# A change to a kernel

A Trainium2 kernel in raw Bass. Each change is traced through the code before it is run; then its result is given, and at the end why.

## The inputs

From the reference program:

~~~python
D_MODEL = 1024
BATCH = 1
SEQ = 256
DEPTH = 1
CHUNK = 64
D_CONV = D_MODEL
CONV_WIDTH = 31
SSM_EXPAND = 2
D_INNER = SSM_EXPAND * D_MODEL
HEAD_DIM = 64
N_SSM_HEADS = D_INNER // HEAD_DIM
D_STATE = 128
N_GROUPS = 4
SSM_CONV_WIDTH = 4
D_XBC = D_INNER + 2 * N_GROUPS * D_STATE
D_FF = ((8 * D_MODEL // 3 + 255) // 256) * 256
IN_COLS = 2 * D_CONV + D_INNER + D_XBC + N_SSM_HEADS + 2 * D_MODEL
NORM_EPS = 1e-6
LN_EPS = 1e-5
DEPTH_2 = 2
N_MIXERS = 2
A_HEADS = 8
A_DK = 128
A_DV = 128
A_CONV = 5
A_W = A_HEADS * A_DK
A_VW = A_HEADS * A_DV
A_CONV_CH = 2 * A_W + A_VW
A_IN = 2 * A_W + 2 * A_VW + 4 * A_HEADS
B_HEADS = 4
B_DK = 128
B_DV = 256
B_RANK = 16
B_TAU = 16.0
B_KW = B_HEADS * B_DK
B_VW = B_HEADS * B_DV
B_IN = 2 * B_KW + 2 * B_VW + 2 * B_RANK
D_FF_2 = 4 * D_MODEL
DEEPNORM_ALPHA = (2 * DEPTH_2) ** 0.25
DEEPNORM_BETA = (8 * DEPTH_2) ** -0.25
RMS_EPS = 1e-6
N_A_LAYERS = (DEPTH_2 + 1) // 2
N_B_LAYERS = DEPTH_2 // 2
F32 = jnp.float32
def setup_inputs(seed=0):
    out = dict(first_inputs(seed))
    for name, value in second_inputs(seed + 1).items():
        if name != "x":
            out[name + "_2"] = value
    return out
def setup_inputs(seed=0):
    import zlib
    import numpy as np
    out = dict(_drawn_inputs(seed))
    spreads = {}
    factors = {'b_ada_mix': 5.066,
     'conv_dw_b': 8.0,
     'conv_ln_w': 3.951,
     'conv_ln_b': 8.0,
     'ssm_conv_b': 8.0,
     'd_skip': 8.0,
     'ssm_norm_w': 2.867,
     'b_ada_ffn': 4.08,
     'a_norm_g_2': 8.0,
     'b_gate_b_2': 5.967,
     'b_norm_g_2': 8.0}
    for name, (base, spread) in spreads.items():
        noise = np.random.default_rng([zlib.crc32(name.encode()), seed]).standard_normal(out[name].shape)
        drawn = base * np.exp(spread * noise) if base else spread * noise
        out[name] = __import__('jax').numpy.asarray(drawn.astype(out[name].dtype))
    for name, factor in factors.items():
        out[name] = (out[name] * factor).astype(out[name].dtype)
    return out
~~~

## The kernel

This version passes the check below. Parts that the changes do not touch are left out, as marked.

~~~python
import math
from contextlib import ExitStack
import concourse.bass as bass
from concourse import mybir
F32 = mybir.dt.float32
F32R = mybir.dt.float32r
I32 = mybir.dt.int32
ALU = mybir.AluOpType
ACT = mybir.ActivationFunctionType
P = 128
T = 256
NT = T // P
D = 1024
DT = D // P
KT = 8
COLS = 256
D_INNER = 2048
NH = 32
NG = 4
# ... lines 20 to 23 left out
CW = 31
# ... lines 25 to 33 left out
class Chain:
    def __init__(self, eng, sem):
        self.eng, self.sem, self.n, self.off = eng, sem, 0, 0
    def link(self, ins):
        self.tick(ins)
        self.wait()
# ... lines 40 to 42 left out
    def wait(self, back=0):
        self.eng.wait_ge(self.sem, self.n - back + self.off)
    def loop(self, j, per, times):
        self.start, self.per, self.times = self.n, per, times
        self.off = j * per
    def done(self):
        assert self.n - self.start == self.per, (self.n - self.start, self.per)
        self.n, self.off = self.start + self.per * self.times, 0
class Section:
    def __init__(self, name, src, nb, kts=(KT,), lo="vector"):
        self.name, self.src, self.nb, self.kts = name, src, nb, list(kts)
# ... lines 54 to 56 left out
def program(nc, a, out):
# ... lines 58 to 63 left out
    w_in = a["w_in"][0]
    a_in = a["a_w_in_2"][0]
    b_in = a["b_w_in_2"][0]
    OFF_Z, OFF_XBC = 2 * D, 2 * D + D_INNER
    OFF_DT = OFF_XBC + D_INNER + 2 * NG * P
    OFF_G = OFF_DT + NH
    A_QKV, A_Z = 3 * D, 3 * D
    A_BA = A_Z + D
    B_QK, B_V, B_R = D, D, 2 * D
    B_GL = 3 * D
    SECS = [
        Section("conv_b", cols(w_in, D), 4),
        Section("conv_a", cols(w_in, 0), 4),
        Section("xbc", cols(w_in, OFF_XBC), 12, lo="gpsimd"),
        Section("z", cols(w_in, OFF_Z), 8, lo="gpsimd"),
        Section("g", cols(w_in, OFF_G), 8, lo="gpsimd"),
        Section("conv_out", cols(a["w_conv_out"][0], 0), 4),
        Section("ssm_out", a["w_ssm_out"][0], 8, (8, 8)),
        Section("w_out", cols(a["w_out"][0], 0), 4, lo="gpsimd"),
        Section("ffn_in", pairs(a["w_ffn_in"][0], 0, D_FF), 22),
        Section("ffn_down", a["w_ffn_down"][0], 16, FF_CHUNKS),
        Section("a_qkv", cols(a_in, 0), 12, lo="gpsimd"),
        Section("a_z", cols(a_in, A_Z), 4, lo="gpsimd"),
# ... lines 87 to 89 left out
        Section("b_qk", cols(b_in, 0), 4),
        Section("b_v", cols(b_in, B_V), 4),
        Section("b_r", cols(b_in, B_R), 4),
# ... lines 93 to 96 left out
    SEC = {s.name: s for s in SECS}
    for k in ("conv_b", "conv_a", "xbc", "z", "g", "conv_out", "ssm_out", "w_out", "ffn_in", "a_qkv"):
        SEC[k].flat = True
    ADA_PLAN = {"conv_b": (1, 1, 1, 1), "conv_a": (1, 1, 1, 1), "ssm_out": (0, 1, 1, 1, 1, 0, 0, 0),
                "ffn_in": (0, 1, 0, 1, 0, 1, 0, 1) + (0,) * 14}
    ADA_FIRST = [("w_ada_mix", b) for b in range(8)]
    ADA_REST = [("w_ada_ffn", b) for b in range(8)] + [("w_ada_mix", b) for b in range(8, 12)] + \
        [("w_ada_ffn", b) for b in range(8, 12)]
    order = [("ada", n) for n in range(len(ADA_FIRST))]
    w = t = o = 0
    before = None
    for s in SECS:
        s.pos, s.ada = [], []
        s.g0, s.w0, s.t0, s.o0 = len(order), w, t, o
        s.ahead = before is not None and before.lo == s.lo
        if before:
            before.next = s
        for b in range(s.nb):
# ... lines 115 to 117 left out
            for _ in range(ADA_PLAN.get(s.name, (0,) * s.nb)[b]):
                s.ada[b].append(sum(k == "ada" for k, _ in order))
                order.append(("ada", s.ada[b][-1]))
        w, t, o = w + s.nb, t + 2 * s.nb, o + 2 * s.nb // s.chunks
        before = s
# ... lines 123 to 130 stand in the diff
        assert b_.flat or not any(a_.ada[-4:])
    def place(s, b, u):
        return s.pos[b] if s.flat else s.g0 + u
    def kt_of(s, u):
        return s.kts[u % s.chunks]
    def over_blocks(eng, s, body, chain=None, per=0):
        if s.flat:
            for b in range(s.nb):
                body(b, b % 4, b == s.nb - 1, b // 4)
            return
        turns = (s.nb - 1) // 4
        if turns:
            with eng.Fori(0, turns) as j:
                if chain:
                    chain.loop(j, per, turns)
                for u in range(4):
                    body(4 * j + u, u, False, j)
                if chain:
                    chain.done()
        for b in range(4 * turns, s.nb):
            body(b, b % 4, b == s.nb - 1, turns)
    with ExitStack() as ctx:
# ... lines 153 to 158 left out
        def sem(name):
            return ctx.enter_context(nc.semaphore(name))
# ... lines 161 to 167 left out
        maskf = at("maskf", 96, [P, 3 * P])
# ... lines 169 to 171 left out
        ident = at("ident", 101, [P, P])
        ones = maskf[:, P:2 * P]
        par = at("par", 102, [P, 768])
# ... lines 175 to 182 left out
        dtb = small("dtb", 2 * NH)
        gab = small("gab", 64)
        dtt = small("dtt", 2 * NH)
        dat = small("dat", 2 * NH)
        spt = [small(f"spt{i}", 64) for i in range(4)]
        dsk = small("dsk", 32 + 16)
        AR = 108
        def ar(name, tile, shape, dt=F32):
            return at(name, AR + tile, shape, dt)
        UP = ar("UP", 0, [P, DT, T + CW - 1])
# ... lines 193 to 201 left out
        DATH = ar("DATH", 21, [P, 2 * NH], F32R)
        DATL = ar("DATL", 21.25, [P, 2 * NH], F32R)
        NEG = ar("NEG", 94, [P, P])
        ADA2A = ar("ADA2A", 78, [P, 2 * D])
        ES = ar("ES", 84, [P, 4, 3 * P])
        CT = ar("CT", 38, [P, DT, T])
        ADAG = ar("ADAG", 54, [P, D])
# ... lines 209 to 214 stand in the diff
        NR = ar("NR", 96, [P, 2, T])
        HIDH = ar("HIDH", 0, [P, 32, T], F32R)
        HIDL = ar("HIDL", 32, [P, 32, T], F32R)
# ... lines 218 to 220 left out
        pm = psum("pm", [P, 4, 512])
        landed = [sem(f"landed{i}") for i in range(4)]
        raw_used = sem("raw_used")
        ada_used = sem("ada_used")
        hi_ready = sem("hi_ready")
# ... lines 226 to 235 stand in the diff
                                                   ("xc", "mean", "sq", "sum", "std", "t", "hh", "hl"))
        ln_ok, full_ok, conv_ok, o_ok = sem("ln_ok"), sem("full_ok"), sem("conv_ok"), sem("o_ok")
        evac_a = sem("evac_a")
# ... lines 239 to 241 left out
        rows, prow = [], {}
        def param(name, ap, n):
            prow[name] = sum(r[1] for r in rows)
# ... lines 245 to 251 stand in the diff
        param("conv_ln_w", vec(a["conv_ln_w"][0]), 8)
        param("conv_ln_b", vec(a["conv_ln_b"][0]), 8)
        param("conv_dw_b", vec(a["conv_dw_b"][0]), 8)
        param("ssm_conv_b", vec(a["ssm_conv_b"][0]), 24)
        param("ssm_norm_w", vec(a["ssm_norm_w"][0]), 16)
        param("norm_ffn_w", vec(a["norm_ffn_w"][0]), 8)
        param("final_norm_w", vec(a["final_norm_w"]), 8)
        param("ssm_conv_w", a["ssm_conv_w"][0].rearrange("w (t p) -> (w t) p", p=P), SW * 24)
        param("conv_dw_w", a["conv_dw_w"][0].rearrange("w (t p) -> (w t) p", p=P), CW * DT)
        param("a_conv", a["a_conv_2"][0].rearrange("w (t p) -> (w t) p", p=P), AW * 24)
        param("a_norm_g", a["a_norm_g_2"], 1)
        param("b_norm_g", vec(a["b_norm_g_2"][0]), 2)
        for k in ("ln1_g", "ln1_b", "ln2_g", "ln2_b"):
            param(k, a[k + "_2"].rearrange("l (t p) -> (l t) p", p=P), 16)
        NPAR = sum(n for _, n in rows)
        NPT = -(-NPAR // P)
        assert NPT <= 6
        def pc(name, i, n=1):
            return par[:, ds(i + prow[name], n)]
        pieces, r0 = [], 0
        for ap, n in rows:
            done = 0
            while done < n:
                m = min(n - done, P - (r0 + done) % P)
                pieces.append((ap[done:done + m, :], (r0 + done) % P, (r0 + done) // P, m))
                done += m
            r0 += n
        def bcast(v, n):
            return bass.AP(tensor=v.tensor, offset=v.offset, ap=[[0, P], [1, n]])
        def ada_src(name, b):
            w = a[name][0].rearrange("(k p) c -> p k c", p=P)
            if b < 8:
                return w[:, b, 0:2 * D]
# ... lines 285 to 291 stand in the diff
                elif gb >= 4:
                    kind, n = order[gb - 4]
                    if kind == "w":
                        sp.wait_ge(raw_used, 2 * (n + 1))
                    else:
                        sp.wait_ge(ada_used, n + 1)
            def load_ada(n):
                name, b = (ADA_FIRST + ADA_REST)[n]
                gb = ADA_AT[n]
                slot_free(gb, None)
                dst = raw[:, gb % 4].rearrange("p k c -> p (k c)")
# ... lines 303 to 310 stand in the diff
                k = kt_of(s, u)
                if s.name == "ffn_in":
                    src = s.src(2 * j + u // 2, u % 2)
                elif s.chunks == 1:
                    src = s.src(b)
                else:
                    pair = 2 * j + u // 2 if s.chunks == 2 else j
                    k0 = sum(s.kts[:u % s.chunks])
                    src = s.src.rearrange("(k p) c -> p k c", p=P)[:, k0:k0 + k, ds(pair * COLS, COLS)]
# ... lines 320 to 327 stand in the diff
            eng.wait_ge(landed[gb % 4], 16 * (gb // 4 + 1) + (0 if s.flat else 4 * (b - u)))
        def split_hi(act, s, b, u, h):
            k = kt_of(s, u)
            if h == 0:
                landed_wait(act, s, b, u)
            tt = 2 * b + s.t0 + h
            act.wait_ge(w_used, tt + 1)
            act.activation(whi[:, (s.t0 + 2 * u + h) % 4, 0:k], raw[:, place(s, b, u) % 4, 0:k, h * P:h * P + P],
                           ACT.Copy).then_inc(hi_ready, 1)
        def split_lo(v, s, b, u, h):
            k = kt_of(s, u)
            slot = (s.t0 + 2 * u + h) % 4
            if h == 0:
                landed_wait(v, s, b, u)
            v.wait_ge(w_used, 2 * b + s.t0 + h + 1)
            v.wait_ge(hi_ready, 2 * b + s.t0 + h + 1)
            v.tensor_tensor(wlo[:, slot, 0:k], raw[:, place(s, b, u) % 4, 0:k, h * P:h * P + P],
                            whi[:, slot, 0:k].bitcast(F32), ALU.subtract).then_inc(raw_used, 1)
        def split_section(eng, split, s, evac, chain=None, per=0, extra=None):
            ahead = s.hi_ahead if split is split_hi else s.lo_done
            next_ahead = s.next and s.next.name != "ffn_in" and (split is split_hi or s.next.ahead)
            if split and not ahead:
                if split is split_lo:
# ... lines 351 to 353 left out
            def body(b, u, last, j):
                for h in range(2):
                    if split and not last:
# ... lines 357 to 364 left out
            over_blocks(eng, s, body, chain, per)
# ... lines 366 to 375 left out
        def pe_first(pe, s, rhs, ready, b, u, j):
            hi_part, lo_part = ready
            for h in range(2):
                pe.wait_ge(hi_ready, 2 * b + s.t0 + h + 1)
                pe.wait_ge(raw_used, 2 * (b + s.w0) + h + 1)
                if s.name == "ffn_in":
                    pe.wait_ge(evac_a, 2 * (2 * j + u // 2) + EV["ffn_in"] + h - 1)
# ... lines 383 to 398 left out
        def pe_section(pe, s, rhs, tok_major=False, free=None, ready=None, after=None):
            pe.wait_ge(acc_free, s.o0 + 4)
            block_ = pe_block(pe, s, rhs, tok_major, free, ready)
            def body(b, u, last, j):
                block_(b, u, last, j)
                if after:
                    after(b)
            over_blocks(pe, s, body)
        def pe_block(pe, s, rhs, tok_major=False, free=None, ready=None):
            def body(b, u, last, j, only=(0, 1)):
# ... lines 409 to 462 left out
        norm_list = [("mix", 0, X), ("conv", 1, ACC), ("ffn", 0, X), ("final", 0, X), ("ln1_0", 1, X), ("ln2_0", 1, X),
                     ("ln1_1", 1, X), ("ln2_1", 1, X)]
        NORM = {}
        for n, (name, mean, src) in enumerate(norm_list):
            NORM[name] = (n, mean, sum(m for _, m, _ in norm_list[:n]), src)
        HN = {"mix": 0, "ffn": 1, "final": 2, "gdn": 3, "ln1_0": 4, "ln2_0": 5, "gla": 6, "ln1_1": 7, "ln2_1": 8}
        FULL = {"mix": 0, "final": 1, "ln1_0": 2, "ln2_0": 3, "ln1_1": 4}
        BEFORE = {"ffn": "w_out", "final": "ffn_down", "ln1_0": "a_out", "ln2_0": "mlp2_0", "ln1_1": "b_out",
                  "ln2_1": "mlp2_1"}
        def src_ready(eng, name, k):
            if name == "mix":
# ... lines 474 to 478 left out
        def norm_pe(pe, name):
            n, mean, nm, src = NORM[name]
            if mean:
                for k in range(DT):
                    src_ready(pe, name, k)
                    m = pe.matmul(pm[:, 0, 0:T], ones, src[:, k], start=k == 0, stop=k == DT - 1)
                m.then_inc(n_mean, 1)
            sq = SQ[name]
            for k in range(DT):
                pe.wait_ge(n_sq, 8 * n + k + 1)
                m = pe.matmul(pm[:, 1, 0:T], ones, sq[:, k], start=k == 0, stop=k == DT - 1)
            m.then_inc(n_sum, 1)
        def norm_act(act, name, shift, dst=None, between=None):
            n, mean, nm, src = NORM[name]
            sq = SQ[name]
            act.preload_act_table_set("natural_log_exp_and_others")
            for k in range(DT):
                if mean:
                    act.wait_ge(n_xc, 8 * nm + k + 1)
                else:
                    src_ready(act, name, k)
                act.activation(sq[:, k], src[:, k], ACT.Square).then_inc(n_sq, 1)
            act.wait_ge(n_sum, n + 1)
            inv_sqrt(act, NR[:, 1], pm[:, 1, 0:T], D, 1 if mean else 0, n_std)
            if between:
                between()
            for k in range(DT):
                act.wait_ge(n_t, 8 * n + k + 1)
                if name == "conv":
                    act.activation(H[:, k], sq[:, k], ACT.Silu, bias=shift(k)).then_inc(u_s, 1)
                    act.wait_ge(u_s, k + 1)
                    act.activation(UH[:, k], H[:, k], ACT.Copy).then_inc(u_hi, 1)
                else:
                    d_ = (HH if dst is None else dst)[:, k]
                    if shift is None:
                        act.activation(d_, sq[:, k], ACT.Copy).then_inc(n_hh, 1)
                    else:
                        act.activation(d_, sq[:, k], ACT.Identity, bias=shift(k)).then_inc(n_hh, 1)
# ... lines 517 to 522 left out
        def norm_dve(v, name, scale, shift, between=None):
            n, mean, nm, src = NORM[name]
            sq = SQ[name]
            if mean:
                v.wait_ge(n_mean, nm + 1)
                for k in range(DT):
                    v.scalar_tensor_tensor(src[:, k], pm[:, 0, 0:T], -1.0 / D, src[:, k], ALU.mult, ALU.add)\
                     .then_inc(n_xc, 1)
            v.wait_ge(n_std, n + 1)
            for k in range(DT):
                v.scalar_tensor_tensor(sq[:, k], src[:, k], scale(k), NR[:, 1], ALU.mult, ALU.mult).then_inc(n_t, 1)
            if name == "ln2_1":
                return
            if between:
                between()
            for k in range(DT):
                if name == "conv":
                    v.wait_ge(u_hi, k + 1)
                    v.tensor_tensor(UL[:, k], H[:, k], UH[:, k].bitcast(F32), ALU.subtract).then_inc(u_lo, 1)
                    continue
                v.wait_ge(n_hh, 8 * HN[name] + k + 1)
                if shift is None:
                    v.tensor_tensor(HL[:, k], sq[:, k], HH[:, k].bitcast(F32), ALU.subtract).then_inc(n_hl, 1)
                else:
                    v.scalar_tensor_tensor(HL[:, k], sq[:, k], shift(k), HH[:, k].bitcast(F32), ALU.add, ALU.subtract)\
                     .then_inc(n_hl, 1)
# ... lines 549 to 554 left out
        def mod_col(i):
            return lambda k: MOD[:, i + k:i + k + 1]
        def par_col(name, i=0):
            return lambda k: pc(name, i + k)
        SQX = ar("SQX", 72, [P, DT, T])
        SQ = {name: SQX for name in NORM}
        SQ["mix"], SQ["conv"] = ACC, CT
# ... lines 562 to 599 left out
        KQ = ar("KQ", 54, [P, 4, 2, T])
        W67 = ar("W67", 64, [P, 2, 2, 2 * P], F32R)
        SS = [ar(f"SS{u}", 68 + 2 * u, [P, NT, T]) for u in range(2)]
        W05 = ar("W05", 84, [P, 3, 2, 2 * P], F32R)
# ... lines 604 to 613 stand in the diff
        u_s, u_hi, u_lo = sem("u_s"), sem("u_hi"), sem("u_lo")
        xbc_ok = sem("xbc_ok")
        xs_t, xs_ok, cb_p, cb_ok = sem("xs_t"), sem("xs_ok"), sem("cb_p"), sem("cb_ok")
        seg_p, e_ok, m_ok, y_p, y_ok = (sem(k) for k in ("seg_p", "e_ok", "m_ok", "y_p", "y_ok"))
# ... lines 618 to 643 left out
        cs = small("cs", 8)
        cum = small("cum", 2 * NH)
# ... lines 646 to 648 left out
        EV = {"xbc": 0, "ffn_in": 24, "a_qkv": 46, "mlp1_0": 70, "mlp1_1": 102}
# ... lines 650 to 663 left out
        def ffn_in_pe(pe):
            s = SEC["ffn_in"]
            def free(b, u, h, j):
                m = 2 * j + u // 2
                if u % 2 == 0:
                    pe.wait_ge(evac_a, 2 * m + EV["ffn_in"] + h - 1)
                else:
                    pe.wait_ge(acc_free, 4 * m + s.o0 + 2 * h + 2)
            def rest_sums3(b):
                if b == 10:
                    pe.wait_ge(rest_part, 3)
                    pe.wait_ge(mod1_ok, 1)
                    for i in range(8):
                        m = pe.matmul(pm[:, 3, i:i + 1], ADAG[:, i * P:i * P + P], ones[:, 0:1], start=True, stop=True)
                    m.then_inc(rest_sum, 1)
            pe_section(pe, s, hrhs, free=free, after=rest_sums3, ready=(lambda k: pe.wait_ge(n_hh, 8 * HN["ffn"] + k + 1),
                                                                lambda k: pe.wait_ge(n_hl, 8 * HN["ffn"] + k + 1)))
        @block.gpsimd
        def _(pool):
            c = Chain(pool, gchain)
            c.link(pool.memset(ident[:], 0.0))
            c.link(pool.affine_select(out=ident[:].bitcast(F32R), in_=ident[:], compare_op=ALU.not_equal, fill=1.0, base=0,
# ... lines 686 to 690 left out
            for m in (maskf, maskb, slo, suo):
                c.link(pool.memset(m[:], 1.0))
            tri(maskf[:, 0:P], -1, 1, 0)
            tri(maskf[:, 2 * P:], -1, 1, 0)
# ... lines 695 to 698 left out
            c.link(pool.memset(NEG[:], -1e30))
            tri(NEG[:], 1, -1, -1)
            pool.nop().then_inc(masks, 1)
# ... lines 702 to 707 stand in the diff
            lo_section(SEC["g"])
            pool.wait_ge(ylo, 16)
            for lv in range(7):
# ... lines 711 to 741 left out
            c.link(pool.memset(glt[NH:NH + 1, :], 1.0))
# ... lines 743 to 759 left out
            for tk, sides in enumerate(((slo[:, 0:P], maskb[:, P:2 * P]), (maskf[:, 0:P], suo[:, 0:P]))):
# ... lines 761 to 763 left out
            pool.nop().then_inc(w_ok, 1)
            norm_pool(pool, "ln2_0", par_col("ln2_b"), X)
            norm_pool(pool, "ln1_1", par_col("ln1_b", 8), X)
# ... lines 767 to 788 stand in the diff
            def conv_b(b, u, h, j):
                tile_done(act, SEC["conv_b"], b, h)
                act.activation(G[:, ds(2 * b + h, 1)], acc[:, out_slot(SEC["conv_b"], u, h), 0:T], ACT.Sigmoid)\
                   .then_inc(acc_free, 1)
            split_section(act, split_hi, SEC["conv_b"], conv_b)
            def a_more(b):
                if b == 0:
                    act.preload_act_table_set("natural_log_exp_and_others")
                    act.wait_ge(dt_in, 16 * 8)
                    act.activation(dtb[:, NH:], dtb[:, NH:], ACT.Exp).then_inc(ez, 1)
                    act.activation(gab[:, 16:32], gab[:, 16:32], ACT.Exp).then_inc(ez, 1)
# ... lines 800 to 802 left out
            split_section(act, split_hi, SEC["conv_a"], None, extra=a_more)
            def conv_first(s, dst, w, bias):
                def evac(b, u, h, j):
                    tile_done(act, s, b, h)
                    act.activation(dst[:, ds(2 * b + h, 1)], acc[:, out_slot(s, u, h), 0:T], ACT.Identity,
                                   scale=pc(w[0], 2 * b + h + w[1]), bias=pc(bias, 2 * b + h) if bias else 0.0)\
# ... lines 809 to 814 left out
            split_section(act, split_hi, SEC["xbc"], conv_first(SEC["xbc"], XBC, ("ssm_conv_w", 3 * 24), "ssm_conv_b"),
# ... lines 816 to 822 left out
            def xbc_silu(quad):
                act.wait_ge(acc_free, SEC["xbc"].o0 + 4 + 4 * quad + 4)
                act.activation(XBC[:, 4 * quad:4 * quad + 4], XBC[:, 4 * quad:4 * quad + 4], ACT.Silu).then_inc(xbc_ok, 1)
# ... lines 826 to 849 left out
            split_section(act, split_hi, SEC["z"], table_evac(SEC["z"], Z, ACT.Silu), extra=z_more)
            def decay(q):
                for u in range(2):
# ... lines 853 to 855 left out
                    act.activation(pm[:, u, T:3 * P], pm[:, u, T:3 * P], ACT.Exp, bias=cum[:, NH + h:NH + h + 1])\
# ... lines 857 to 864 left out
            act.preload_act_table_set("natural_log_exp_and_others")
# ... lines 866 to 868 left out
            for q in range(16):
                b = q // 2 + 1
                split_hi(act, SEC["g"] if b < 8 else SEC["conv_out"], b % 8, b % 4, q % 2)
# ... lines 872 to 887 left out
                if q == 14:
                    for k in range(DT):
                        act.wait_ge(n_t, 8 * NORM["conv"][0] + k + 1)
                        act.activation(CT[:, k], CT[:, k], ACT.Silu, bias=pc("conv_ln_b", k)).then_inc(u_s, 1)
# ... lines 892 to 896 left out
            def conv_more(b):
                if b == 0:
                    y_square(3)
                    act.activation(G[:, 0:8], G[:, 0:8], ACT.Sigmoid).then_inc(cg_ok, 1)
                    act.preload_act_table_set("natural_log_exp_and_others")
# ... lines 902 to 904 left out
                elif b == 2:
                    act.wait_ge(w_used, SEC["conv_out"].t0 + 4)
                    for k in range(16):
                        if k % 4 == 0:
                            act.wait_ge(yn, k // 4 + 1)
                        act.activation(YH[:, k], XBC[:, k], ACT.Copy, scale=pc("ssm_norm_w", k)).then_inc(yhi, 1)
                    act.activation(G[:, 8:16], G[:, 8:16], ACT.Sigmoid).then_inc(sgate_ok, 1)
            split_section(act, split_hi, SEC["conv_out"], None, extra=conv_more)
# ... lines 913 to 917 left out
            split_section(act, split_hi, SEC["ssm_out"], None, extra=merged_hi)
# ... lines 919 to 921 left out
            split_section(act, split_hi, SEC["w_out"], None)
            def ffn_hi():
                for h in range(2):
                    split_hi(act, SEC["ffn_in"], 0, 0, h)
                act.wait_ge(mod_ok, 1)
            norm_act(act, "ffn", mod_col(24), between=ffn_hi)
            def ffn_gate(b, u, h, j):
                if u % 2 == 0:
                    tile_done(act, SEC["ffn_in"], b, h)
                    q = (u // 2) * 2 + h
                    act.wait_ge(acc_free, 2 * b + SEC["ffn_in"].o0 + 2 * h - 2)
                    act.activation(TMP[:, q], acc[:, out_slot(SEC["ffn_in"], u, h), 0:T], ACT.Silu)\
# ... lines 934 to 937 left out
            def qkv_first(b, u, h, j):
                s = SEC["a_qkv"]
                tile_done(act, s, b, h)
                act.activation(QKV[:, 2 * b + h], acc[:, out_slot(s, u, h), 0:T], ACT.Copy,
                               scale=pc("a_conv", 2 * b + h + 2 * 24)).then_inc(evac_a, 1)
            def qkv_silu(b):
                act.wait_ge(acc_free, SEC["a_qkv"].o0 + 4 + 2 * b + 2)
                act.activation(QKV[:, 2 * b:2 * b + 2], QKV[:, 2 * b:2 * b + 2], ACT.Silu).then_inc(qkv_ok, 2)
# ... lines 946 to 1014 left out
            for g in range(2):
# ... lines 1016 to 1036 left out
                for u in range(2):
                    act.wait_ge(vna_ok, 2 * g + u + 1)
                    for hh, h in enumerate(heads(2 * g + u)):
# ... lines 1040 to 1051 left out
            for h in range(2):
                split_hi(act, SEC["a_out"], 0, 0, h)
            for u in range(2):
                head_hi(2 + u)
            split_section(act, split_hi, SEC["a_out"], None)
            norm_act(act, "ln1_0", par_col("ln1_b"))
            def mlp(k):
# ... lines 1059 to 1066 left out
                split_section(act, split_hi, s, relu)
                split_section(act, split_hi, SEC[f"mlp2_{k}"], None)
                norm_act(act, f"ln2_{k}", par_col("ln2_b", 8 * k), X if k else None)
            mlp(0)
            act.wait_ge(gz, 1)
            for d in range(2):
                act.dma_start(gw[16 * d:16 * d + 16, d, :], a["b_gate_w2_2"][0, d]).then_inc(gw_in, 16)
                act.dma_start(gw[NH:NH + 1, d, :], a["b_gate_b_2"][0, d:d + 1]).then_inc(gw_in, 16)
# ... lines 1075 to 1092 left out
            def qk_more(b):
                if b == 1:
                    act.wait_ge(gl_p, 1)
                    act.activation(glt[0:NH], pm[0:NH, 3, 0:T], ACT.Copy).then_inc(gl_ok, 1)
                elif b == 3:
                    act.preload_act_table_set("natural_log_exp_and_others")
# ... lines 1099 to 1106 left out
            split_section(act, split_hi, SEC["b_qk"], b_qk, extra=qk_more)
            split_section(act, split_hi, SEC["b_v"], b_v, extra=v_more)
            split_section(act, split_hi, SEC["b_r"], table_evac(SEC["b_r"], RG, ACT.Silu))
# ... lines 1110 to 1120 left out
            act.preload_act_table_set("natural_log_exp_and_others")
# ... lines 1122 to 1139 left out
            split_section(act, split_hi, SEC["b_out"], None)
            norm_act(act, "ln1_1", par_col("ln1_b", 8))
# ... lines 1142 to 1146 left out
                act.wait_ge(ot_ok, 2 * tk + 2)
                act.dma_start(out[0].rearrange("(t p) d -> p t d", p=P)[:, tk], XOUT[:, tk]).then_inc(out_sem, 16)
        @block.vector
        def _(v):
# ... lines 1151 to 1161 stand in the diff
                    ins = v.tensor_scalar(dst, src, cs[:, k:k + 1], None, ALU.mult)
                else:
                    ins = v.scalar_tensor_tensor(dst, src, cs[:, k:k + 1], dst, ALU.mult, ALU.add)
                if free:
                    ins.then_inc(ada_used, 1)
                else:
                    c.link(ins)
            for n, (name, b) in enumerate(ADA_FIRST):
                v.wait_ge(landed[n % 4], 16 * (n // 4 + 1))
# ... lines 1171 to 1188 stand in the diff
                gb = ADA_AT[n8]
                v.wait_ge(landed[gb % 4], 16 * (gb // 4 + 1))
                v.wait_ge(ada_used, n8)
                r = raw[:, gb % 4].rearrange("p k c -> p (k c)")
# ... lines 1193 to 1198 left out
            def b_more(b):
                for n in SEC["conv_b"].ada[b]:
                    ada_rest(n - 8)
            split_section(v, split_lo, SEC["conv_b"], None, extra=b_more)
            def conv_a(b, u, h, j):
                tile_done(v, SEC["conv_a"], b, h)
                v.tensor_tensor(UP[:, ds(2 * b + h, 1), CW - 1:], acc[:, out_slot(SEC["conv_a"], u, h), 0:T],
# ... lines 1206 to 1222 left out
            def steps():
                v.wait_ge(dt_p, 1)
                v.wait_ge(dt_in, 16 * 8)
                for tk in range(NT):
                    c.link(v.tensor_tensor(spt[0][:, tk * NH:tk * NH + NH], pm[:, 2, tk * NH:tk * NH + NH],
                                           dtb[:, 0:NH], ALU.add))
                c.link(v.scalar_tensor_tensor(spt[1][:], spt[0][:], -1.0, spt[0][:], ALU.mult, ALU.max))
                v.nop().then_inc(sp_x, 1)
            def log_decays():
                v.wait_ge(ez, 1)
                for tk in range(NT):
                    c.link(v.scalar_tensor_tensor(dat[:, tk * NH:tk * NH + NH], dtt[:, tk * NH:tk * NH + NH], -1.0,
                                                  dtb[:, NH:], ALU.mult, ALU.mult))
# ... lines 1236 to 1238 left out
                c.link(v.tensor_copy(dsk[0:64, NH:], dsk[0:64, 0:NH:2]))
                c.link(v.tensor_copy(dsk[64:P, NH:], dsk[64:P, 1:NH:2]))
                v.nop().then_inc(dat_ok, 1)
            def a_more(b):
                if b == 0:
                    steps()
                elif b == 2:
                    softplus(0, spt[0][:, 0:2 * NH], dtt[:])
# ... lines 1247 to 1251 left out
            split_section(v, split_lo, SEC["conv_a"], conv_a, extra=a_more)
            v.wait_ge(ada_used, 8 + 8)
            v.nop().then_inc(rest_part, 1)
            TAPS = [(i, w_) for tiles in ((0, 1, 2, 3), (4, 5), (6, 7)) for w_ in range(CW) for i in tiles]
            tapped, sums, late = {}, {}, []
            def taps(n):
                for _ in range(min(n, len(TAPS))):
                    i, w_ = TAPS.pop(0)
                    src, at_ = UP[:, i, w_:w_ + T], slice(i % 2 * T, i % 2 * T + T)
                    sum_ = acc[:, 2, at_] if late else pm[:, i // 2 % 2, at_]
                    wt = pc("conv_dw_w", i + w_ * DT)
                    if w_ == 0:
# ... lines 1264 to 1266 left out
                        c.tick(v.tensor_scalar(sum_, src, wt, pc("conv_dw_b", i), ALU.mult, ALU.add))
                    else:
                        c.wait(c.n - tapped[i])
                        c.tick(v.scalar_tensor_tensor(ACC[:, i] if w_ == CW - 1 else sum_, src, wt, sums.get(i, sum_),
                                                      ALU.mult, ALU.add))
                    tapped[i], sums[i] = c.n, sum_
            def conv_rest(s, dst, w, shifts):
                def evac(b, u, h, j):
# ... lines 1275 to 1277 left out
                    for n, (tap, sh) in enumerate(shifts):
# ... lines 1279 to 1281 left out
                        ins = v.scalar_tensor_tensor(d_, x_, pc(w, i + 24 * tap), d_, ALU.mult, ALU.add)
# ... lines 1283 to 1290 left out
            def xbc_more(b):
                taps(2)
                if b == 3:
                    v.wait_ge(cum_p, 1)
                    v.wait_ge(lnd_ok, 1)
                    v.tensor_tensor(cum[:], dtt[:], pm[:, 2, 0:2 * NH], ALU.subtract).then_inc(bias_ok, 1)
                    v.wait_ge(rest_sum, 1)
                    c.link(v.tensor_tensor(MOD[:, 24:40], pm[:, 3, 0:16], pc("b_ada_ffn", 0, 16), ALU.add))
                    c.link(v.scalar_tensor_tensor(MOD[:, 32:40], MOD[:, 32:40], 1.0, pc("norm_ffn_w", 0, 8), ALU.add,
# ... lines 1300 to 1316 left out
            def y_out(q):
                v.wait_ge(y_p, 2 * q + 2)
                yt, half = XBC[:, q], y_bank(q)
                v.scalar_tensor_tensor(half, yt, dsk[:, NH + q:NH + q + 1], half, ALU.mult, ALU.add).then_inc(y_ok, 1)
# ... lines 1321 to 1323 left out
            for q in range(16):
# ... lines 1325 to 1342 left out
                elif q == 15:
                    v.wait_ge(raw_used, 2 * SEC["conv_out"].w0)
# ... lines 1345 to 1351 left out
            def conv_out(b, u, h, j):
                tile_done(v, SEC["conv_out"], b, h)
# ... lines 1354 to 1356 left out
                v.tensor_tensor(H[:, i], acc[:, out_slot(SEC["conv_out"], u, h), 0:T], G[:, i], ALU.mult)\
# ... lines 1358 to 1417 left out
            def ffn_lo():
                v.wait_ge(raw_used, 2 * SEC["ffn_in"].w0)
# ... lines 1420 to 1422 left out
            def ffn_up(b, u, h, j):
                s = SEC["ffn_in"]
                if u % 2 == 1:
# ... lines 1426 to 1428 left out
                    v.wait_ge(evac_a, EV["ffn_in"] + 4 * j + 2 * (u // 2) + h + 1)
# ... lines 1430 to 1464 left out
            def decay_sides(h):
# ... lines 1466 to 1470 left out
                v.tensor_scalar(GM[:, 2 * h + 1], maskf[:, 0:P], gcol(gd, 0, 1, h), None, ALU.mult).then_inc(gm_l, 1)
# ... lines 1472 to 1528 left out
            def head_lo(l):
                v.wait_ge(n_hh, 8 * HN["gdn"] + 2 * l + 2)
                v.tensor_tensor(HL[:, 2 * l:2 * l + 2], H[:, 2 * l:2 * l + 2], HH[:, 2 * l:2 * l + 2].bitcast(F32),
                                ALU.subtract).then_inc(n_hl, 2)
            for u in range(2):
                beta_side(u, u)
            for g in range(2):
# ... lines 1536 to 1582 left out
                for u in range(2):
                    l = 2 * g + u
                    v.wait_ge(r_p, l + 1)
                    for hh, h in enumerate(heads(l)):
# ... lines 1587 to 1591 left out
                for u in range(2):
                    l = 2 * g + u
                    v.wait_ge(s2_p, l + 1)
                    for hh, h in enumerate(heads(l)):
# ... lines 1596 to 1602 left out
            for h in range(2):
                split_lo(v, SEC["a_out"], 0, 0, h)
# ... lines 1605 to 1607 left out
            split_section(v, split_lo, SEC["a_out"], residual(SEC["a_out"], None))
            norm_dve(v, "ln1_0", par_col("ln1_g"), par_col("ln1_b"))
            def mlp(k):
# ... lines 1611 to 1620 left out
                split_section(v, split_lo, s, lo, c, 8)
                s2 = SEC[f"mlp2_{k}"]
                v.wait_ge(full_ok, 8 * FULL[f"ln1_{k}"] + 8)
                split_section(v, split_lo, s2, residual(s2, None))
                norm_dve(v, f"ln2_{k}", par_col("ln2_g", 8 * k), par_col("ln2_b", 8 * k))
# ... lines 1626 to 1639 left out
            split_section(v, split_lo, SEC["b_qk"], None)
            split_section(v, split_lo, SEC["b_v"], None, extra=v_more)
            split_section(v, split_lo, SEC["b_r"], None, extra=r_more)
# ... lines 1643 to 1659 left out
            def take(g, i):
# ... lines 1661 to 1663 left out
                id2 = bass.AP(tensor=ident[:].tensor, offset=ident[:].offset, ap=[ident[:].ap[0], [0, 2], [1, P]])
# ... lines 1665 to 1682 left out
            def gated(h):
                v.wait_ge(hc_ok, h + 1)
                for k in (2 * h, 2 * h + 1):
                    c.tick(v.scalar_tensor_tensor(H[:, k], H[:, k], pc("b_norm_g", k % 2), RG[:, k], ALU.mult, ALU.mult))
# ... lines 1687 to 1693 left out
            def heads_lo(i):
                v.wait_ge(n_hh, 8 * HN["gla"] + 4 * i + 4)
                v.wait_ge(hr2_ok, i + 1)
                v.tensor_tensor(HL[:, 4 * i:4 * i + 4], H[:, 4 * i:4 * i + 4], HH[:, 4 * i:4 * i + 4].bitcast(F32),
                                ALU.subtract).then_inc(n_hl, 4)
# ... lines 1699 to 1716 left out
            split_section(v, split_lo, SEC["b_out"], residual(SEC["b_out"], None))
            norm_dve(v, "ln1_1", par_col("ln1_g", 8), par_col("ln1_b", 8))
            mlp(1)
        @block.tensor
        def _(pe):
# ... lines 1722 to 1727 stand in the diff
                    d_, tk = 2 * q + i // 2, i % 2
                    m = pe.transpose(acc[:, q, i * P:i * P + P], XIN[:, tk, d_ * P:d_ * P + P], ident[:])
                m.then_inc(xt_p, 1)
            pe.wait_ge(par_in, 16 * len(pieces))
            for bk in range(2):
                for i in range(4 * bk, min(4 * bk + 4, NPT)):
                    n = min(P, NPAR - P * i)
                    m = pe.transpose(pm[:, bk, (i % 4) * P:(i % 4) * P + n], PRW[0:n, i, :], ident[0:n, 0:n])
                m.then_inc(par_t, 1)
            def ada_sums(n, src, done, i0=0):
# ... lines 1738 to 1744 stand in the diff
                return (lambda k: pe.wait_ge(n_hh, 8 * HN[name] + k + 1),
                        lambda k: pe.wait_ge(n_hl, 8 * HN[name] + k + 1))
            pe_section(pe, SEC["conv_b"], hrhs, ready=h_parts("mix"))
            def small_tok(w_, src, done):
                pe.wait_ge(dt_in, 16 * 8)
                for tk in range(NT):
                    for k in range(DT):
                        m = pe.matmul(pm[:, 2, tk * NH:tk * NH + NH], src[:, k, tk * P:tk * P + P], w_[:, k],
                                      start=k == 0, stop=k == DT - 1)
                m.then_inc(done, 1)
            pe.wait_ge(full_ok, 8 * FULL["mix"] + 8)
            small_tok(ws1, H, dt_p)
            pe_section(pe, SEC["conv_a"], hrhs)
            def xbc_more(b):
                if b == 2:
                    pe.wait_ge(dat_ok, 1)
                    pe.matmul(pm[:, 2, 0:2 * NH], maskf[:, 0:P], dat[:], start=True, stop=True).then_inc(cum_p, 1)
# ... lines 1762 to 1764 left out
            def xs_turn(g_, tk):
                pe.wait_ge(xbc_ok, 3 + g_)
                pe.wait_ge(xs_ok, 2 * g_ + tk)
                for i in range(4):
                    m = pe.transpose(pm[:, 3, i * P:i * P + P], XBC[:, 4 * g_ + i, tk * P:tk * P + P], ident[:])
# ... lines 1770 to 1788 left out
            twice = maskf[:, 0:P].bitcast(F32R)
# ... lines 1790 to 1792 left out
            def decays(q):
# ... lines 1794 to 1797 left out
                for u in range(2):
# ... lines 1799 to 1803 left out
                    for n, dat_ in enumerate((DATH, DATL)):
                        d0, d1 = every(dat_[:, h:h + 1]), every(dat_[:, NH + h:NH + h + 1])
                        pe.matmul(pm[:, u, 0:2 * P], d0, maskf[:, 0:2 * P].bitcast(F32R), start=n == 0, stop=False, **kw)
                        pe.matmul(tail, d1, twice, start=False, stop=False, **kw)
                    pe.matmul(diag, ident[:].bitcast(F32R), never, start=False, stop=True, **kw).then_inc(seg_p, 1)
# ... lines 1809 to 1825 left out
            for q in range(16):
# ... lines 1827 to 1831 left out
                elif q == 10:
                    pe.wait_ge(xs_ok, 8)
                    pe.wait_ge(conv_ok, 1)
                    for k in range(DT):
                        m = pe.matmul(pm[:, 3, 0:T], ones, ACC[:, k], start=k == 0, stop=k == DT - 1)
                    m.then_inc(n_mean, 1)
                elif q == 12:
                    pe.wait_ge(n_sq, 8 * NORM["conv"][0] + 8)
                    for k in range(DT):
                        m = pe.matmul(pm[:, 3, 0:T], ones, CT[:, k], start=k == 0, stop=k == DT - 1)
# ... lines 1842 to 1845 left out
            def y_sums(b):
                if b == 0:
                    pe.wait_ge(ysq, 4)
                    for gi in range(NG):
                        for k in range(4):
                            m = pe.matmul(pm[:, gi // 2, (gi % 2) * T:(gi % 2) * T + T], ones, Z[:, 4 * gi + k],
                                          start=k == 0, stop=k == 3)
                    m.then_inc(ysum, 1)
            pe_section(pe, SEC["conv_out"], urhs, ready=(lambda k: pe.wait_ge(u_hi, k + 1),
# ... lines 1855 to 1871 left out
            def gates(b):
                if b == 0:
                    pe.wait_ge(n_t, 8 * NORM["final"][0] + 8)
                    small_tok(ws2, SQX, ba_p)
# ... lines 1876 to 1879 left out
            for q in range(4):
                for i in range(4):
                    s_ = 4 * q + i
                    o_ = pm[:, q, i * P:i * P + P]
                    pe.matmul(o_, LF[:, s_], maskf[:, 0:P], start=True, stop=False)
                    m = pe.matmul(o_, LB[:, s_], maskb[:, P:2 * P], start=False, stop=True)
                m.then_inc(eg_p, 1)
            def rows(b):
                if b == 0:
                    pe.wait_ge(ee_a, 1)
                    for i, (side, tk, d) in enumerate(((slo[:, 0:P], 0, 0), (suo[:, 0:P], 1, 1), (maskf[:, 0:P], 1, 0),
# ... lines 1891 to 1895 left out
                    for q in range(4):
                        pe.wait_ge(ee_a, q + 1)
                        pe.matmul(pm[:, q], ones, GM[:, 4 * q:4 * q + 4], start=True, stop=True).then_inc(br_p, 1)
# ... lines 1899 to 2052 left out
            def exponents(g):
                h, p = divmod(g, 4)
                for tk in range(NT):
                    if g > 1:
                        pe.wait_ge(gx_ok, 2 * g - 4 + tk + 1)
                    for d in range(2):
                        o_ = acc[:, 2 * (g % 2) + tk, d * T:d * T + T]
                        w_ = W05[:, p, d] if p < 3 else W67[:, tk, d]
# ... lines 2061 to 2137 left out
~~~

## The check

Each version is built for the chip and then run in the instruction-level simulator with its race detector on. The run must end, and the outputs must be finite and agree with the reference within bounds. A version can fail by a data race, a semaphore race, a deadlock, NaN or inf, wrong values, a read of memory that it has not written, or a refusal by the build. The simulator fills memory that was never written with NaN and refuses most reads of bytes that still belong to an earlier tile.

## Change 1, to the kernel above

~~~diff
--- before.py
+++ after.py
@@ -123,8 +123,8 @@
     before.next = None
     SEC["a_out"].ahead, SEC["a_z"].next = True, None
     for s in SECS:
-        s.hi_ahead = s.name != "conv_b"
-        s.lo_done = s.ahead or s.name in ("conv_out", "ffn_in")
+        s.hi_ahead = True
+        s.lo_done = s.ahead or s.name in ("conv_b", "conv_out", "ffn_in")
     ADA_AT = [i for i, (k, _) in enumerate(order) if k == "ada"]
     assert len(ADA_AT) == len(ADA_FIRST) + len(ADA_REST)
     for a_, b_ in zip(SECS, SECS[1:]):
@@ -209,6 +209,7 @@
         XT = at("XT", 72, [P, 2, NT, 512])
         YH = at("YH", 80, [P, 16, T], F32R)
         PRW = ar("PRW", 78, [P, 6, P])
+        CIN = ar("CIN", 81, [DT, P])
         XIN = ar("XIN", 22, [P, NT, D])
         ADA = ar("ADA", 30, [P, 2 * D])
         MOD = ar("MOD", 95, [P, 48])
@@ -226,10 +227,13 @@
         w_used = sem("w_used")
         acc_free = sem("acc_free")
         vchain, achain, gchain = sem("vchain"), sem("achain"), sem("gchain")
-        par_in, x_in = sem("par_in"), sem("x_in")
+        par_in, x_in, dt_in = sem("par_in"), sem("x_in"), sem("dt_in")
+        ws1 = ar("ws1", 91, [P, DT, NH])
+        ws2 = ar("ws2", 92, [P, DT, NH])
+        ws3 = ar("ws3", 93, [P, DT, NH])
         masks = sem("masks")
         par_t, par_ok = sem("par_t"), sem("par_ok")
-        silu_c = sem("silu_c")
+        silu_c, c_in, c_p = sem("silu_c"), sem("c_in"), sem("c_p")
         ada_part, ada_sum, mod_ok = sem("ada_part"), sem("ada_sum"), sem("mod_ok")
         xt_p, x_ok = sem("xt_p"), sem("x_ok")
         n_xc, n_mean, n_sq, n_sum, n_std, n_t, n_hh, n_hl = (sem(f"norm_{k}") for k in
@@ -245,7 +249,6 @@
             rows.append((ap, n))
         def vec(v):
             return v.rearrange("(t p) -> t p", p=P)
-        param("c", vec(a["c"][0]), 8)
         param("b_ada_mix", vec(a["b_ada_mix"][0]), 24)
         param("b_ada_ffn", vec(a["b_ada_ffn"][0]), 24)
         param("norm_mix_w", vec(a["norm_mix_w"][0]), 8)
@@ -285,7 +288,6 @@
             return w[:, 2 * (b - 8):2 * (b - 8) + 2, 2 * D:3 * D]
         @block.sync
         def _(sp):
-            sp.dma_start(XIN[:], a["x"][0].rearrange("(t p) d -> p t d", p=P)).then_inc(x_in, 16)
             def slot_free(gb, w):
                 if not isinstance(gb, int):
                     sp.wait_ge(raw_used, 2 * (w - 3))
@@ -303,8 +305,18 @@
                 if b >= 8:
                     dst = dst.rearrange("p (k c) -> p k c", k=2)
                 sp.dma_start(dst, ada_src(name, b)).then_inc(landed[gb % 4], 16)
-            for n in range(len(ADA_FIRST)):
+            for n in range(4):
                 load_ada(n)
+            sp.dma_start(XIN[:], a["x"][0].rearrange("(t p) d -> p t d", p=P)).then_inc(x_in, 16)
+            sp.dma_start(dtb[:, 0:NH], bcast(a["dt_bias"][0], NH)).then_inc(dt_in, 16)
+            sp.dma_start(dtb[:, NH:], bcast(a["a_log"][0], NH)).then_inc(dt_in, 16)
+            sp.dma_start(dsk[:, 0:NH], bcast(a["d_skip"][0], NH)).then_inc(dt_in, 16)
+            load_ada(4)
+            sp.dma_start(gab[:, 0:16], bcast(a["a_dt_bias_2"][0].rearrange("d h -> (d h)"), 16)).then_inc(dt_in, 16)
+            sp.dma_start(gab[:, 16:32], bcast(a["a_alog_2"][0].rearrange("d h -> (d h)"), 16)).then_inc(dt_in, 16)
+            load_ada(5)
+            load_ada(6)
+            load_ada(7)
             def load(s, b, u, j):
                 slot = place(s, b, u) % 4
                 slot_free(s.pos[b] if s.flat else b + s.g0, b + s.w0)
@@ -320,8 +332,13 @@
                 sp.dma_start(raw[:, slot, 0:k, :], src).then_inc(landed[slot], 16)
                 for n in s.ada[b] if s.flat else ():
                     load_ada(n)
+            def with_sides(s, b, u, j):
+                load(s, b, u, j)
+                if s.name == "conv_b" and b == 1:
+                    for w_, src, off in ((ws1, w_in, OFF_DT), (ws2, a_in, A_BA), (ws3, b_in, B_GL)):
+                        sp.dma_start(w_[:], src.rearrange("(k p) c -> p k c", p=P)[:, :, off:off + NH]).then_inc(dt_in, 16)
             for n, s in enumerate(SECS):
-                over_blocks(sp, s, lambda b, u, last, j, s=s: load(s, b, u, j))
+                over_blocks(sp, s, lambda b, u, last, j, s=s: with_sides(s, b, u, j))
             sp.wait_ge(out_sem, 16 * 2)
         def landed_wait(eng, s, b, u):
             gb = place(s, b, u)
@@ -604,10 +621,6 @@
         gw = at("gw", 72, [NH + 1, 2, 512])
         glt = at("glt", 76, [NH + 1, T])
         XOUT = ar("XOUT", 0, [P, NT, D])
-        ws1 = ar("ws1", 91, [P, DT, NH])
-        ws2 = ar("ws2", 92, [P, DT, NH])
-        ws3 = ar("ws3", 93, [P, DT, NH])
-        dt_in = sem("dt_in")
         dt_p, sp_x, sp_e = sem("dt_p"), sem("sp_x"), sem("sp_e")
         ez = sem("ez")
         rest_part, rest_sum = sem("rest_part"), sem("rest_sum")
@@ -702,6 +715,7 @@
             def lo_section(s):
                 split_section(pool, split_lo, s, None)
             pool.wait_ge(mod0_ok, 1)
+            pool.wait_ge(n_hl, 8)
             norm_pool(pool, "mix", mod_col(0), H)
             lo_section(SEC["xbc"])
             lo_section(SEC["z"])
@@ -767,22 +781,22 @@
         @block.scalar
         def _(act):
             c = Chain(act, achain)
-            for ap, p0, i, m in pieces:
+            act.dma_start(CIN[:], vec(a["c"][0])).then_inc(c_in, 16)
+            act.preload_act_table_set("silu_and_others")
+            for n, (ap, p0, i, m) in enumerate(pieces):
+                if n == 4:
+                    act.wait_ge(c_p, 1)
+                    act.activation(cs[:], pm[:, 2, 0:DT], ACT.Silu).then_inc(silu_c, 1)
+                    act.preload_act_table_set("natural_log_exp_and_others")
                 act.dma_start(PRW[p0:p0 + m, i, :], ap).then_inc(par_in, 16)
-            act.dma_start(dtb[:, 0:NH], bcast(a["dt_bias"][0], NH)).then_inc(dt_in, 16)
-            act.dma_start(dtb[:, NH:], bcast(a["a_log"][0], NH)).then_inc(dt_in, 16)
-            act.dma_start(dsk[:, 0:NH], bcast(a["d_skip"][0], NH)).then_inc(dt_in, 16)
-            act.dma_start(gab[:, 0:16], bcast(a["a_dt_bias_2"][0].rearrange("d h -> (d h)"), 16)).then_inc(dt_in, 16)
-            act.dma_start(gab[:, 16:32], bcast(a["a_alog_2"][0].rearrange("d h -> (d h)"), 16)).then_inc(dt_in, 16)
-            for w_, src, off in ((ws1, w_in, OFF_DT), (ws2, a_in, A_BA), (ws3, b_in, B_GL)):
-                act.dma_start(w_[:], src.rearrange("(k p) c -> p k c", p=P)[:, :, off:off + NH]).then_inc(dt_in, 16)
             for q in range(4):
                 act.wait_ge(xt_p, q + 1)
                 act.activation(X[:, 2 * q:2 * q + 2], acc[:, q].rearrange("p (d t) -> p d t", d=2), ACT.Copy)\
                    .then_inc(x_ok, 1)
-            act.wait_ge(par_ok, 2)
-            act.activation(cs[:], pc("c", 0, 8), ACT.Silu).then_inc(silu_c, 1)
-            norm_act(act, "mix", mod_col(0))
+            def conv_b_hi():
+                for h in range(2):
+                    split_hi(act, SEC["conv_b"], 0, 0, h)
+                norm_act(act, "mix", mod_col(0), between=conv_b_hi)
             def o_hi(i):
                 act.wait_ge(o_ok, i + 1)
                 act.activation(HH[:], H[:], ACT.Copy).then_inc(n_hh, 8)
@@ -1151,11 +1165,7 @@
             c = Chain(v, vchain)
             c.link(v.memset(sc[:, 0:1], RMS_EPS))
             c.link(v.memset(sc[:, 1:2], LN_EPS))
-            for bk in range(2):
-                v.wait_ge(par_t, bk + 1)
-                n = min(512, NPAR - 512 * bk)
-                v.tensor_copy(par[:, 512 * bk:512 * bk + n], pm[:, bk, 0:n]).then_inc(par_ok, 1)
-            v.wait_ge(par_ok, 2)
+            c.link(v.memset(UP[:, :, 0:CW - 1], 0.0))
             v.wait_ge(silu_c, 1)
             def ada_step(dst, src, k, first, free):
                 if first:
@@ -1171,18 +1181,24 @@
                 if n:
                     v.wait_ge(ada_used, n)
                 ada_step(ADA[:], raw[:, n % 4].rearrange("p k c -> p (k c)"), b, b == 0, True)
+                if n == 3:
+                    for bk in range(2):
+                        v.wait_ge(par_t, bk + 1)
+                        m = min(512, NPAR - 512 * bk)
+                        v.tensor_copy(par[:, 512 * bk:512 * bk + m], pm[:, bk, 0:m]).then_inc(par_ok, 1)
+                    v.wait_ge(par_ok, 2)
             v.wait_ge(ada_used, len(ADA_FIRST))
             v.nop().then_inc(ada_part, 1)
+            split_lo(v, SEC["conv_b"], 0, 0, 0)
             v.wait_ge(ada_sum, 1)
             c.link(v.tensor_tensor(MOD[:, 0:16], pm[:, 3, 0:16], pc("b_ada_mix", 0, 16), ALU.add))
             c.link(v.scalar_tensor_tensor(MOD[:, 8:16], MOD[:, 8:16], 1.0, pc("norm_mix_w", 0, 8), ALU.add, ALU.mult))
             v.nop().then_inc(mod0_ok, 1)
-            norm_dve(v, "mix", mod_col(8), mod_col(0))
+            norm_dve(v, "mix", mod_col(8), mod_col(0), lambda: split_lo(v, SEC["conv_b"], 0, 0, 1))
             def o_lo(i, name):
                 v.nop().then_inc(o_ok, 1)
                 v.wait_ge(n_hh, 8 * HN[name] + 8)
                 v.tensor_tensor(HL[:], H[:], HH[:].bitcast(F32), ALU.subtract).then_inc(n_hl, 8)
-            c.link(v.memset(UP[:, :, 0:CW - 1], 0.0))
             def ada_rest(n):
                 name, b = ADA_REST[n]
                 n8 = n + len(ADA_FIRST)
@@ -1722,6 +1738,8 @@
             pe.sem_inc(w_used, 4)
             pe.sem_inc(acc_free, 4)
             pe.wait_ge(masks, 2)
+            pe.wait_ge(c_in, 16)
+            pe.transpose(pm[:, 2, 0:DT], CIN[:], ident[0:DT, 0:DT]).then_inc(c_p, 1)
             pe.wait_ge(x_in, 16)
             for q in range(4):
                 for i in range(4):
@@ -1738,7 +1756,11 @@
                 for i in range(n):
                     m = pe.matmul(pm[:, 3, i:i + 1], src[:, i0 + i * P:i0 + i * P + P], ones[:, 0:1], start=True, stop=True)
                 m.then_inc(done, 1)
+            pe.wait_ge(par_ok, 2)
             norm_pe(pe, "mix")
+            pe.wait_ge(silu_c, 1)
+            for _ in range(10):
+                pe.matmul(pm[:, 2, 0:T], ones, maskf[:, 0:T], start=True, stop=True)
             pe.wait_ge(ada_part, 1)
             ada_sums(16, ADA, ada_sum)
             def h_parts(name):
~~~

### Trace

1. The diff, hunk by hunk.
 - `s.hi_ahead = True` for all sections; `lo_done` gains `conv_b`.
 - New `CIN` at tile 81, 512 bytes on 8 partitions.
 - `ws1..3` and `dt_in` are defined earlier; new `c_in`, `c_p`.
 - `param("c")` is removed, so every parameter row moves up by 8.
 - SP: four ADA loads, then `XIN`, three `dt_in` loads, ADA 4, two `dt_in` loads, ADA 5 to 7; `ws1..3` follow conv_b block 1.
 - The old `ws1..3` and `dt_in` definitions go.
 - Pool: `wait_ge(n_hl, 8)` before the mix norm.
 - ACT: `CIN` load, silu of `pm[:, 2, 0:8]` into `cs`, the parameter DMAs, four `X` copies, then `def conv_b_hi()`.
 - DVE: early `UP` memset; the `par` copies move after ADA 3; `split_lo` of block 0 stands in two places.
 - PE: `CIN` transpose to bank 2, `wait_ge(par_ok, 2)`, ten matmuls on bank 2.

2. `dt_in` count. SP issues 3 + 2 + 3 = 8 DMAs of 16 each, 128 in all, and the waits ask for `16 * 8`. Only the full sum satisfies them, so mixed partial completions do no harm. Can SP reach the `ws` loads? The order is ADA 0 to 7 at gb 0..7, conv_b 0 at 8, ADA at 9, conv_b 1 at 10, ADA at 11. Gb 10 needs `ada_used >= 7` and gb 11 needs 8. DVE supplies these from gb 0..7, so no loop arises here.

3. The `c` path. `CIN` has shape [8, 128]; `pe.transpose(pm[:, 2, 0:DT], CIN[:], ident[0:DT, 0:DT])` gives [128, 8] in fp32. PE waits for `masks` and `c_in`. ACT waits for `c_p` when n == 4; the printed parameter rows alone give more than four pieces, so that branch runs. `cs` is written and `silu_c` reaches 1. DVE waits for `silu_c` before the first `ada_step`.

4. Bank 2. PE writes it, ACT reads it, and PE overwrites it with the ten matmuls only after `pe.wait_ge(silu_c, 1)`. Each of those has `start=True`. Engine increments fire on completion, so the bank changes hands safely.

5. Banks 0 and 1. The PE parameter transposes fill them and DVE copies them after ADA 3. `norm_pe` writes `pm[:, 1, 0:T]`; `pe.wait_ge(par_ok, 2)` stands before it. Does DVE reach those copies? It needs ADA 0..3 landed and `par_t` 2; PE's transposes need `x_in`, `par_in` and nothing from the norm. They are reached. The `sc` memsets precede `par_ok` in DVE's linked chain, so a norm going through PE would see them.

6. `CIN` and `PRW` lie at 81 to 81.5 and 78 to 81, so they are disjoint. `ADA2A` covers 78 to 86, but DVE writes it only after `silu_c` and `par_t` have closed both reads. The place of `ACC`, which the mix norm squares into, is left out and is not judged.

7. Who now makes the mix squares? The removed line stood at the level of the block: `norm_act(act, "mix", mod_col(0))`. The new text is:
 `def conv_b_hi():`
 `    for h in range(2):`
 `        split_hi(act, SEC["conv_b"], 0, 0, h)`
 `    norm_act(act, "mix", mod_col(0), between=conv_b_hi)`
 The last line has the indentation of the `for`, so it belongs to the function body. The kernel's `ffn_hi` shows the other shape: its `norm_act` stands outside the `def`. Is `conv_b_hi` called from elsewhere? The name is new and appears only inside itself; unchanged lines cannot depend on a new local of this block. The function is never called, so ACT emits neither the norm nor the two block 0 splits.

8. PE by hand. After `par_ok` 2 it enters `norm_pe(pe, "mix")` with n = 0, mean = 0. It waits `n_sq >= 8 * 0 + 0 + 1 = 1`. The increments of `n_sq` for the mix norm come from ACT's squares in `norm_act`. The next such call on ACT lies beyond conv_b, whose `evac` is `tile_done(act, SEC["conv_b"], b, h)` and waits for conv_b tiles. PE computes those only after this norm. So PE waits for `n_sq` and ACT waits for PE: a cycle.

9. DVE and Pool. DVE finishes ADA 7 and increments `ada_part`. PE, held in the norm, never issues `ada_sums`, so `v.wait_ge(ada_sum, 1)` stays at 0. `mod0_ok` never comes, so Pool stops too. SP later stops at `slot_free` for raw slots that DVE no longer releases.

10. Could DVE touch bad data before that? `split_lo(v, SEC["conv_b"], 0, 0, 0)` waits `hi_ready >= 1`. With `hi_ahead` True, ACT skips block 0 and its body goes to the branch `if split and not last`, whose content is left out. If it splits block 1 before the evacuation, it writes `whi` slot (0 + 2) % 4 = 2 after `w_used >= 3`, preset to 4, and lifts `hi_ready` to 1. DVE would then subtract `whi` slot 0, which no printed line has written. The order inside the body and the simulator's reaction to that read decide whether it is reported before the stall. This stays possible; the stall in step 8 does not depend on it.

11. Pool's `wait_ge(n_hl, 8)` follows `mod0_ok`. DVE gives 8 `n_hl` in `norm_dve` without needing Pool, so it adds no cycle of its own.

12. Weighing. The added DMAs, banks and counts close. The uncalled `conv_b_hi` removes every `n_sq` increment for the mix norm, and PE stops at its first wait on every schedule. A read of unwritten `whi` slot 0 may show up just before, but rests on lines left out. The forecast is a hang, with the unwritten read as the second candidate.

Verdict before the run: it deadlocks (chance of passing: 2 in 100).

### Result

The version read memory that it had not written, or went out of bounds.

~~~text
RuntimeError: Attempt to read data for sbuf tensor whi_50 (id: 7) accessed memory that's uninitialized
~~~

## Trying a fix

Step 7 found the fault, and step 10 foresaw its message: `whi_50 (id: 7)` is likely `whi`, whose slot 0 the uncalled `conv_b_hi` leaves unwritten. The repair must make ACT run the mix norm and both block 0 splits, so the `norm_act` line leaves the function.

~~~diff
--- before.py
+++ after.py
@@ -797,5 +797,5 @@
                 for h in range(2):
                     split_hi(act, SEC["conv_b"], 0, 0, h)
-                norm_act(act, "mix", mod_col(0), between=conv_b_hi)
+            norm_act(act, "mix", mod_col(0), between=conv_b_hi)
             def o_hi(i):
                 act.wait_ge(o_ok, i + 1)
~~~

ACT now makes the squares, and `conv_b_hi` lifts `hi_ready` to 1 and 2 after writing `whi` slots 0 and 1, so each `split_lo` reads written bytes. PE's norm needs no `ada_sum`, so DVE waiting for `hi_ready` 1 before `ada_sum` closes no cycle. The `sc` memsets reach ACT through `par_ok` and `n_sum`. The early loads and the left-out body of `split_section` could hide a second fault, but the printed counts agree. Chance of passing: 92 in 100.

The patched version passed the check.

The pass confirms that the misplaced `norm_act` call was the fault and that the version runs to its end with right values; the patched version was not run on a chip. The patch cures the fault: it moves one line to block level, so that ACT emits the norm and both splits with their waits, and it gives up no part of the change. No run tested the early loads, the ten matmuls or Pool's new wait alone.

## Why change 1 failed

By the code, a counted wait names a slot only if the producer emits its splits in the counted order. Before the change, `s.hi_ahead` was False for conv_b, so by `if split and not ahead:` block 0 was the section's own task, though the lines that split it there are left out.

A chip would be harmed too, by the code (not run): DVE would subtract stale bytes, and PE would wait for `n_sq` for ever.

The trace in hindsight. Step 12 weighed the two candidates wrongly. Steps 7 and 10 had the cause and the read of `whi` slot 0, yet step 12 put the stall first because it comes "on every schedule". A stall on `n_sq` stops only PE at once; the other engines run on until they block, so a bad read reachable before then is reported first.

Step 9 took DVE from `ada_part` straight to `v.wait_ge(ada_sum, 1)` and passed over the `split_lo` between them, which step 10 brought back. Step 10 left the order inside the body open. The printed `if split and not last:` is the first statement of the `h` loop, and `tile_done` belongs to the evacuation callback. That points to the split of block 1 coming first, though the call itself is not printed; the result agrees.

Step 6 says when DVE writes `ADA2A`, but no printed line shows that write. The failing version was not run as far as the hang of step 8; the patched version ended, so its moved call leaves no such hang.

To carry over. When a change moves a producer's work into a callback, check that a call which is itself reached passes or invokes it. If it is not, follow each other engine up to its own blocking wait, since a counted semaphore lifted by a later block can admit a read of an unwritten slot before the stall is noticed.
